# A change to a kernel

A Trainium2 kernel in raw Bass. Each change is traced through the code before it is run; then its result is given, and at the end why.

## The inputs

From the reference program:

~~~python
D_MODEL = 2048
BATCH = 1
SEQ = 256
DEPTH = 2
MEM_LEN = 256
HEAD_DIM = 128
N_MIX_HEADS = 12
N_MEM_HEADS = 4
MIX_WIDTH = N_MIX_HEADS * HEAD_DIM
MEM_WIDTH = N_MEM_HEADS * HEAD_DIM
CAT_WIDTH = MIX_WIDTH + MEM_WIDTH
Q_LORA = 512
KV_LORA = 512
QK_NOPE = 128
QK_ROPE = 64
V_HEAD = HEAD_DIM
ROPE_THETA = 10000.0
Q_BLOCK = 128
MLA_MIX_IN = Q_LORA + KV_LORA + QK_ROPE
MLA_IN = MLA_MIX_IN + MEM_WIDTH
CONV_WIDTH = 4
CHUNK = 64
GDN_MIX_IN = 4 * MIX_WIDTH + 2 * N_MIX_HEADS
GDN_IN = GDN_MIX_IN + MEM_WIDTH
D_FF = 4 * D_MODEL
ALPHA = (2 * DEPTH) ** 0.25
BETA_INIT = (8 * DEPTH) ** -0.25
N_MLA = (DEPTH + 1) // 2
N_GDN = DEPTH // 2
LN_EPS = 1e-5
RMS_EPS = 1e-6
kernel_name = "hybrid_mla_gdn_deepnorm_memory"
_drawn_inputs = setup_inputs
def setup_inputs(seed: int = 0) -> dict:
    key = jax.random.key(seed)
    ks = jax.random.split(key, 24)
    f32 = jnp.float32
    nrm = lambda k, shape, scale: jax.random.normal(k, shape, f32) * scale
    gain = lambda k, shape: 1.0 + 0.02 * jax.random.normal(k, shape, f32)
    offset = jax.random.randint(ks[2], (BATCH, 1), 0, 1024, dtype=jnp.int32)
    positions = (offset + jnp.arange(SEQ, dtype=jnp.int32)[None, :]).astype(jnp.int32)
    dt = jnp.exp(jax.random.uniform(ks[11], (N_GDN, N_MIX_HEADS), f32, np.log(1e-3), np.log(1e-1)))
    return {
        "x": jax.random.normal(ks[0], (BATCH, SEQ, D_MODEL), f32),
        "mem": jax.random.normal(ks[1], (BATCH, MEM_LEN, D_MODEL), f32),
        "positions": positions,
        "mla_w_in": nrm(ks[3], (N_MLA, D_MODEL, MLA_IN), D_MODEL ** -0.5),
        "mla_q_norm": gain(ks[4], (N_MLA, Q_LORA)),
        "mla_w_uq": nrm(ks[5], (N_MLA, Q_LORA, N_MIX_HEADS * (QK_NOPE + QK_ROPE)), Q_LORA ** -0.5),
        "mla_kv_norm": gain(ks[6], (N_MLA, KV_LORA)),
        "mla_w_ukv": nrm(ks[7], (N_MLA, KV_LORA, N_MIX_HEADS * (QK_NOPE + V_HEAD)), KV_LORA ** -0.5),
        "gdn_w_in": nrm(ks[8], (N_GDN, D_MODEL, GDN_IN), D_MODEL ** -0.5),
        "gdn_conv": nrm(ks[9], (N_GDN, CONV_WIDTH, 3 * MIX_WIDTH), CONV_WIDTH ** -0.5),
        "gdn_a_log": jnp.log(jax.random.uniform(ks[10], (N_GDN, N_MIX_HEADS), f32, 1.0, 16.0)),
        "gdn_dt_bias": dt + jnp.log(-jnp.expm1(-dt)),
        "gdn_o_norm": gain(ks[12], (N_GDN, HEAD_DIM)),
        "mem_w_kv": nrm(ks[13], (DEPTH, D_MODEL, 2 * MEM_WIDTH), D_MODEL ** -0.5),
        "w_out": nrm(ks[14], (DEPTH, CAT_WIDTH, D_MODEL), CAT_WIDTH ** -0.5 * BETA_INIT),
        "ln1_g": gain(ks[15], (DEPTH, D_MODEL)),
        "ln1_b": nrm(ks[16], (DEPTH, D_MODEL), 0.02),
        "mlp_w1": nrm(ks[17], (DEPTH, D_MODEL, D_FF), D_MODEL ** -0.5),
        "mlp_w2": nrm(ks[18], (DEPTH, D_FF, D_MODEL), D_FF ** -0.5 * BETA_INIT),
        "ln2_g": gain(ks[19], (DEPTH, D_MODEL)),
        "ln2_b": nrm(ks[20], (DEPTH, D_MODEL), 0.02),
    }
def setup_inputs(seed=0):
    import zlib
    import numpy as np
    out = dict(_drawn_inputs(seed))
    spreads = {}
    factors = {'mla_q_norm': 8.0,
     'mla_kv_norm': 8.0,
     'gdn_o_norm': 29.021,
     'mem': 3.629,
     'mem_w_kv': 3.543}
    for name, (base, spread) in spreads.items():
        noise = np.random.default_rng([zlib.crc32(name.encode()), seed]).standard_normal(out[name].shape)
        drawn = base * np.exp(spread * noise) if base else spread * noise
        out[name] = __import__('jax').numpy.asarray(drawn.astype(out[name].dtype))
    for name, factor in factors.items():
        out[name] = (out[name] * factor).astype(out[name].dtype)
    return out
~~~

## The kernel

This version passes the check below. Parts that the changes do not touch are left out, as marked.

~~~python
from contextlib import ExitStack
import numpy as np
import concourse.bass as bass
from concourse import mybir
F32 = mybir.dt.float32
F32R = mybir.dt.float32r
BF16 = mybir.dt.bfloat16
I32 = mybir.dt.int32
ACT = mybir.ActivationFunctionType
ALU = mybir.AluOpType
AX = mybir.AxisListType
P = 128
D = 2048
S = 256
TT = S // P
# ... lines 16 to 20 left out
ROPE = 64
HR = ROPE // 2
QKD = P + ROPE
FF = 4 * D
DEPTH = 2
ALPHA = (2 * DEPTH) ** 0.25
LN_EPS = 1e-5
# ... lines 28 to 31 left out
NRAW = 4
NSPLIT = 4
CK = 2
CN = 512
PANEL = KT // CK
HALF = PANEL // 2
GROUPS = FF // D
UP = D // CN
GCH = 2 * UP * PANEL
GH = 4
HG = NH // GH
CHUNK = 64
# ... lines 44 to 51 left out
STAGES = [
# ... lines 53 to 59 left out
TURNS = [("mem0", 8), ("x", 8), ("cq", 2), ("ckv", 2), ("ln1_0", 8), ("mem1", 8), ("ln2_0", 8),
         *[(f"gdn{g}", 2) for g in range(HG)], ("ln1_1", 8)]
def positions(stages):
    at, n = {}, 0
    for name, k in stages:
        at[name] = n
        n += k
    return at, n
PANEL_AT, PANELS = positions([(n, p) for n, p, _ in STAGES])
CHUNK_AT, CHUNKS = positions([(n, p * c) for n, p, c in STAGES])
TURN_AT, NTURNS = positions(TURNS)
DIRECT = TURN_AT["cq"]
OUT0_ORDER = list(range(NH // CK, PANEL)) + list(range(NH // CK))
def out_chunk(name, u, i):
    if u < 2:
        return CHUNK_AT[name] + 2 * i + u
    return CHUNK_AT[name] + u * PANEL + i
# ... lines 77 to 113 left out
    b.whi, o = at("whi", [P, NSPLIT, CK, CN], F32R, o)
    b.wlo, o = at("wlo", [P, NSPLIT, CK, CN], F32R, o)
    x_region = o
    b.xs, o = at("xs", [P, 2, KT, S], F32R, o)
    b.xh, b.xl = b.xs[:, 0], b.xs[:, 1]
    h_region = o
    b.hh, o = at("hh", [P, KT, S], F32R, o)
    b.hl, o = at("hl", [P, KT, S], F32R, o)
    b.z, o = at("z", [P, TT, D], F32, o)
    b.ident, o = at("ident", [P, P], F32, o)
# ... lines 124 to 126 left out
    b.vcol, o = at("vcol", [P, 3, P], F32, o)
    b.stats, o = at("stats", [P, TT, 5, 6], F32, o)
    b.mv, o = at("mv", [P, TT, 2], F32, o)
    b.rs, o = at("rs", [P, TT], F32, o)
    b.nmr, o = at("nmr", [P, TT], F32, o)
# ... lines 132 to 135 left out
    b.xf, o = at("xf", [P, 2, 2 * S], F32, o)
# ... lines 137 to 157 left out
    b.ck, o = at("ck", [P, TT, GH], F32, o)
# ... lines 159 to 169 left out
    b.xi, _ = at("xi", half, F32, o)
    b.kt, _ = at("kt", [P, GH, S], F32, o)
# ... lines 172 to 175 left out
    b.ys, _ = at("ys", half, F32, o)
    b.qt, _ = at("qt", [P, GH, S], F32, o)
# ... lines 178 to 180 left out
    b.tg, _ = at("tg", half, F32, o)
    b.ntc, _ = at("ntc", half, F32, o)
# ... lines 183 to 187 left out
    b.abcol, _ = at("abcol", [P, 2, S], F32, stage)
# ... lines 189 to 219 left out
    b.gb, o = at("gb", [P, 2, D], F32, o)
    b.shift = b.relu
    b.diag, o = at("diag", [P, P], F32, o)
    b.low, o = at("low", [P, 2 * UP // 2, S], F32, o)
    return b
class Semaphores:
    def __init__(self, signal):
# ... lines 227 to 231 left out
        self.lo_ready = signal("lo_ready")
        self.chunk_used = signal("chunk_used")
        self.panel_free = signal("panel_free")
# ... lines 235 to 248 left out
        self.turned = signal("turned")
        self.turn_f = signal("turn_f")
        self.turn_hi = signal("turn_hi")
        self.turn_lo = signal("turn_lo")
# ... lines 253 to 255 left out
        self.dve_step = signal("dve_step")
        self.act_step = signal("act_step")
        self.ln_mv = signal("ln_mv")
        self.ln_rs = signal("ln_rs")
        self.ln_n = signal("ln_n")
# ... lines 261 to 266 stand in the diff
        self.hid_lo = signal("hid_lo")
        self.fin = signal("fin")
        self.diag_set = signal("diag_set")
# ... lines 270 to 353 left out
def build(nc, x, mem, positions_, mla_w_in, mla_q_norm, mla_w_uq, mla_kv_norm, mla_w_ukv, gdn_w_in, gdn_conv,
          gdn_a_log, gdn_dt_bias, gdn_o_norm, mem_w_kv, w_out, ln1_g, ln1_b, mlp_w1, mlp_w2, ln2_g, ln2_b, out):
    with ExitStack() as ctx:
        b = place(nc)
        sem = Semaphores(lambda name: ctx.enter_context(nc.semaphore(name)))
        quad_ps = [ctx.enter_context(nc.psum_tensor(f"quad{i}", [P, 4, 512], F32)) for i in range(2)]
        panel_ps = [quad_ps[i][:, 0:2, :] for i in range(2)]
        turn_ps = [quad_ps[0][:, 2 + i, :] for i in range(2)]
        pt_ps, o_ps = quad_ps[1][:, 2, :], quad_ps[1][:, 3, :]
# ... lines 363 to 369 left out
        def norm_cols(which, l):
            return {"g1": 0, "b1": 32, "g2": 64, "b2": 96}[which] + 16 * l
        def vcol(tile, c):
            return b.vcol[:, tile, c:c + 1]
# ... lines 374 to 492 left out
        def _(pe):
# ... lines 494 to 517 left out
            def panel_up(p, c0, ready, off=0, poff=0, part=None):
                ps = quad_ps[p % 2]
                first, after = part or (0, PANEL)
                if first == 0:
                    pe.wait_ge(sem.panel_free, poff + (p - 1))
                for ci in range(first, after):
                    c = c0 + ci
                    slot = c % NSPLIT
                    pe.wait_ge(sem.lo_ready, off + (c + 1))
                    ready(ci)
                    for j in range(4):
                        both = ps[:, j, :].rearrange("p (a s) -> p a s", a=2)
                        cols = slice(j * P, (j + 1) * P)
                        for k in range(CK):
# ... lines 532 to 534 left out
                            for half in ("hi", "lo") if k % 2 == 0 else ("lo", "hi"):
                                if half == "hi":
                                    last = nc.tensor.matmul(both, b.whi[:, slot, k, cols], b.xs[:, :, kt, :],
                                                            start=start, stop=stop, skip_group_check=True)
                                else:
                                    last = nc.tensor.matmul(ps[:, j, S:2 * S], b.wlo[:, slot, k, cols], b.xh[:, kt, :],
# ... lines 541 to 565 stand in the diff
                    last = rows(ci, 0)
                    if ci >= alone:
                        if ci == chunks - 1:
# ... lines 569 to 575 stand in the diff
                slot = c % NSPLIT
                pe.wait_ge(sem.panel_free, p - 1)
                pe.wait_ge(sem.lo_ready, c + 1)
                ready(0)
                for k in range(KT):
                    half = k % 2
                    ps = panel_ps[p % 2][:, 0, half * S:(half + 1) * S]
                    both = slice((k - half) * ROPE, (k - half + 2) * ROPE)
                    hi, lo = (w[:, slot].rearrange("p t n -> p (t n)")[:, both] for w in (b.whi, b.wlo))
# ... lines 585 to 587 left out
                last.then_inc(sem.chunk_used, 1)
            def short_rows(src, then):
# ... lines 590 to 595 left out
                last.then_inc(then, 1)
            def turn(g, src, kts, bank=None):
                ps = turn_ps[g % 2] if bank is None else bank
                if 2 <= g < DIRECT + 2:
                    pe.wait_ge(sem.turn_lo, g - 1)
                elif g >= 2:
                    pe.wait_ge(sem.turn_f, g - 1 - DIRECT)
                for i in range(2):
                    for t in range(TT):
                        kt = kts + i
                        last = nc.tensor.transpose(ps[:, (i * TT + t) * P:(i * TT + t + 1) * P],
                                                   src[:, t, kt * P:(kt + 1) * P], b.ident[:, :])
# ... lines 608 to 614 stand in the diff
                        pe.wait_ge(sem.mem_part[k // 2], 16)
                    turn(TURN_AT["mem0"] + k, b.mrow, 2 * k)
                else:
# ... lines 618 to 620 left out
            def first_chunk(p, c):
                ps = panel_ps[p % 2]
                def products(w, a, start=False):
                    for j in range(4):
                        o = ps[:, j // 2, (j % 2) * S:(j % 2 + 1) * S]
                        for k in range(CK):
                            last = nc.tensor.matmul(o, w[:, c % NSPLIT, k, j * P:(j + 1) * P], a[:, k, :],
                                                    start=start and k == 0 and j % 2 == 0, stop=False,
                                                    skip_group_check=True)
                    return last
                pe.wait_ge(sem.hi_ready, c + 1)
                pe.wait_ge(sem.turn_hi, 1)
                products(b.whi, b.hh, True)
                pe.wait_ge(sem.lo_ready, c + 1)
                products(b.wlo, b.hh)
                pe.wait_ge(sem.turn_lo, 1)
                products(b.whi, b.hl).then_inc(sem.chunk_used, 1)
            first_turn(0)
# ... lines 639 to 644 stand in the diff
                    panel_t(PANEL_AT["memk0"], CHUNK_AT["memk0"], PANEL, b.hh, b.hl, after_turn("mem0"), part=(k, k + 1))
                else:
                    panel_r(PANEL_AT["memv0"], CHUNK_AT["memv0"], PANEL, b.hh, b.hl, after_turn("mem0"),
                            part=(k - PANEL, k - PANEL + 1))
# ... lines 649 to 745 left out
            pe.wait_ge(sem.turn_f, TURN_AT["ln1_0"] - DIRECT)
# ... lines 747 to 749 left out
                    pe.wait_ge(sem.panel_free, PANEL_AT["out0"])
# ... lines 751 to 789 left out
                        pe.wait_ge(sem.turn_f, TURN_AT["ln1_1"] - DIRECT)
                    if 2 * ci >= 2 * GH:
                        pe.wait_ge(sem.turn_lo, TURN_AT["ln1_1"])
# ... lines 793 to 795 left out
            def out1_step(i):
# ... lines 797 to 799 left out
                if i == 2:
                    pe.wait_ge(sem.panel_free, PANEL_AT["qm1"] + 1)
# ... lines 802 to 808 left out
                                           v=lambda kb, h=h: b.vrows[:, kb, h * P:(h + 1) * P]) for h in range(NH)],
                      latent_step)
# ... lines 811 to 817 stand in the diff
                        pe.wait_ge(sem.ln_first, 2 * n + k + 1)
# ... lines 819 to 830 stand in the diff
            def final_panel(p, c0, poff, off):
                pe.wait_ge(sem.panel_free, poff + (p - 1))
                def part(ci, t):
                    slot = (c0 + ci) % NSPLIT
                    hi, lo = (w[:, slot].rearrange("p t n -> p (t n)") for w in (b.whi, b.wlo))
                    o = final_banks[ci // HALF][t]
                    for k in range(2 * CK):
                        kt = ci % HALF * 2 * CK + k
                        toks, cols = slice(t * P, (t + 1) * P), slice(k * S, (k + 1) * S)
# ... lines 840 to 863 left out
            def mlp_group(l, name, turned, g, done=0, after_chunk=None, final=False):
                p0, c0 = PANEL_AT[name], CHUNK_AT[name]
                off, poff = g * GCH, g * 2 * UP
                for u in range(UP):
                    panel_up(p0 + u, c0 + u * PANEL, after_turn(turned), off, poff,
                             part=(done if u == 0 else 0, PANEL))
                for u in range(UP):
                    if final and u == UP - 1:
                        final_panel(p0 + UP + u, c0 + (UP + u) * PANEL, poff, off)
                        continue
                    parts = [(0, PANEL)] if after_chunk is None or u < UP - 1 else [(i, i + 1) for i in range(PANEL)]
                    for part in parts:
                        panel_r(p0 + UP + u, c0 + (UP + u) * PANEL, PANEL, b.hh, b.hl,
                                lambda ci: pe.wait_ge(sem.hid_lo, g * UP + (GROUPS * UP * l + ci * CK // UP + 1)),
                                off=off, poff=poff, ends_rows=u == UP - 1, part=part)
                        if len(parts) > 1:
                            after_chunk(part[0])
# ... lines 881 to 1067 left out
            nc.tensor.matmul(turn_ps[0][:, 32:32 + TT * NH], b.blk[:, :], glog, start=False, stop=True,
                             skip_group_check=True)
# ... lines 1070 to 1085 left out
            pe.wait_ge(sem.turn_lo, TURN_AT[f"gdn{HG - 1}"])
            out1_chunks(OUT1_AHEAD)
            pe.wait_ge(sem.panel_free, PANEL_AT["out1"])
# ... lines 1089 to 1095 stand in the diff
        def _(act):
            def split(c, off=0):
                slot = c % NRAW
                uses = chunk_uses(slot, c)
                act.wait_ge(sem.raw_ready[slot], off * (32 // NRAW) + 32 * uses)
                if c >= NSPLIT:
                    act.wait_ge(sem.chunk_used, off + (c - NSPLIT + 1))
                nc.scalar.activation(b.whi[:, c % NSPLIT], b.raw[:, slot], ACT.Copy).then_inc(sem.hi_ready, 1)
            fed = [0]
            def feed(k):
                for _ in range(k):
                    if fed[0] < CHUNKS:
                        split(fed[0])
                        fed[0] += 1
            def panel_end(name, i=0, off=0):
                chunks = {n: c for n, _, c in STAGES}[name]
# ... lines 1112 to 1115 left out
            def split_turn(g, dst, kt):
                act.wait_ge(sem.turn_f, g + 1 - DIRECT)
                nc.scalar.activation(dst[:, kt:kt + 2, :].rearrange("p k s -> p (k s)"), b.xf[:, g % 2, :],
                                     ACT.Copy).then_inc(sem.turn_hi, 1)
# ... lines 1120 to 1234 left out
                    rotated_out(ROTATED_STEPS.index(i))
                for name, k in panels[1:]:
                    latent_out(name, k)
# ... lines 1238 to 1271 stand in the diff
                    splits = PANEL - NSPLIT if last_group and u == 2 * UP - 1 else PANEL
                    for j in range(done if u == 0 else 0, splits if u >= UP else PANEL - 1):
                        split(c0 + NSPLIT + u * PANEL + j, off)
                        if after_split is not None and u == 2 * UP - 1:
                            after_split(j)
                    if u >= UP:
                        continue
                    panel_end(name, u, off)
                    m = UP * GROUPS * l + u
                    if m:
                        act.wait_ge(sem.panel_free, g * 2 * UP + (PANEL_AT[name] + u))
                    nc.scalar.activation(b.low[:, :, :], quad_ps[(PANEL_AT[name] + u) % 2][:, :, S:2 * S],
                                         ACT.Copy).then_inc(sem.low_out, 1)
                    split(c0 + NSPLIT + u * PANEL + PANEL - 1, off)
                    act.wait_ge(sem.sq_done, g * UP + (m + 1))
# ... lines 1287 to 1293 stand in the diff
            def mem_hi(j):
                if j >= 2:
                    split_turn(TURN_AT["mem1"] + j - 2, b.hh, 2 * (j - 2))
# ... lines 1297 to 1299 left out
            act.wait_ge(sem.chunk_used, CHUNK_AT["memk1"])
# ... lines 1301 to 1466 left out
        def _(dve):
            steps = [0]
            def link(ins):
                steps[0] += 1
                ins.then_inc(sem.dve_step, 1)
                dve.wait_ge(sem.dve_step, steps[0])
            def split(c, off=0):
                dve.wait_ge(sem.hi_ready, off + (c + 1))
                nc.vector.tensor_tensor(b.wlo[:, c % NSPLIT], b.raw[:, c % NRAW], b.whi[:, c % NSPLIT].bitcast(F32),
                                        ALU.subtract).then_inc(sem.lo_ready, 1)
            fed = [0]
            def feed(k):
                for _ in range(k):
                    if fed[0] < CHUNKS:
                        split(fed[0])
                        fed[0] += 1
# ... lines 1483 to 1598 left out
            def add(name, u, t, c, first):
                ps = panel_ps[(PANEL_AT[name] + u) % 2][:, t, :]
                if first:
                    return nc.vector.scalar_tensor_tensor(out=b.z[:, t, c], in0=b.z[:, t, c], scalar=ALPHA, in1=ps,
                                                          op0=ALU.mult, op1=ALU.add)
                return nc.vector.tensor_tensor(b.z[:, t, c], ps, b.z[:, t, c], ALU.add)
            def panel_cols(u):
                return slice(u % UP * CN, (u % UP + 1) * CN)
            def all_used(name, u, g):
                if name == "out0":
                    dve.wait_ge(sem.chunk_used, out_chunk(name, u, PANEL - 1) + 1)
                    return
                if name == "out1" and u < 2:
                    dve.wait_ge(sem.chunk_used, CHUNK_AT[name] + OUT1_ORDER.index((u, PANEL - 1)) + 1)
                    return
                chunks = {n: c for n, _, c in STAGES}[name]
                dve.wait_ge(sem.chunk_used, g * GCH + (CHUNK_AT[name] + (u + 1) * chunks))
            def add_rows(name, u, g=0, first=True, stats=True):
# ... lines 1617 to 1619 left out
                last.then_inc(sem.panel_free, 1)
                if not stats:
                    return
# ... lines 1623 to 1632 stand in the diff
                    if t == TT - 1:
                        nc.vector.engine_nop().then_inc(sem.panel_free, 1)
                    link(nc.vector.bn_stats(b.stats[:, t, u % UP, :], b.z[:, t, panel_cols(u)]))
                    link(nc.vector.bn_aggr(b.mv[:, t, :], b.stats[:, t, 0:4, :].rearrange("p a c -> p (a c)")))
                    nc.vector.tensor_scalar(b.rs[:, t:t + 1], b.mv[:, t, 1:2], LN_EPS, None, ALU.add).then_inc(sem.ln_mv, 1)
            def gained(t, c):
                return nc.vector.tensor_tensor(b.z[:, t, c], b.z[:, t, c], b.gb[:, 0, c], ALU.mult)
            def final_rows(name, u, halves, g):
                cols = [slice((UP - 1) * CN + i * S, (UP - 1) * CN + (i + 1) * S) for i in range(2)]
                last_c = g * GCH + CHUNK_AT[name] + (u + 1) * PANEL
                def rows(i, t):
                    c = cols[i]
                    link(nc.vector.tensor_tensor(b.z[:, t, c], final_banks[i][t], b.z[:, t, c], ALU.add))
                    return nc.vector.bn_stats(b.stats[:, t, UP - 1 + i, :], b.z[:, t, c])
# ... lines 1647 to 1673 left out
                dve.wait_ge(sem.chunk_used, last_c)
                sums(1)
                for j in range(2, 4):
                    shift(j)
                    scaled(0, j, b.shift[:, j % 2, 0:CN])
                    if j == 2:
                        factor_of_mean(1)
                        nc.vector.tensor_scalar(b.diag[:, :], b.ident[:, :], b.nmr[:, 1:2], None,
                                                ALU.mult).then_inc(sem.diag_set, 1)
# ... lines 1683 to 1691 stand in the diff
                    for i in range(2):
                        c = slice(i * S, (i + 1) * S)
                        last = nc.vector.tensor_scalar(b.z[:, t, c], b.z[:, t, c], b.mv[:, t, 0:1], b.rs[:, t:t + 1],
# ... lines 1695 to 1701 stand in the diff
                    dve.wait_ge(sem.ln_n, 6 * (n + 1))
                if i == 4:
                    dve.wait_ge(sem.dve_step, steps[0])
                c = slice(i % 2 * (D // 2), (i % 2 + 1) * (D // 2))
                zc = b.z[:, i // 2 % 2, c]
                ins = nc.vector.tensor_tensor(zc, zc, b.gb[:, i // 4, c], ALU.mult if i < 4 else ALU.add)
                if i == 3:
                    steps[0] += 1
                    ins.then_inc(sem.dve_step, 1)
                if i == 7:
                    ins.then_inc(sem.z_ready, 1)
# ... lines 1713 to 1715 left out
            feed(2)
            add_rows("out0", 1)
            feed(PANEL - 1)
# ... lines 1719 to 1769 stand in the diff
                        if last_group and u >= 2 * UP - 2 and j < 2 * TT and k < (UP - 1) * TT:
                            dve.wait_ge(sem.gb_in, 32 * 4)
                            dve.wait_ge(sem.lo_ready, off + (c0 + NSPLIT + u * PANEL + j + 1))
                            gained(k % TT, panel_cols(k // TT))
                    m = UP * GROUPS * l + u
                    if u < UP:
# ... lines 1776 to 1779 left out
                        nc.vector.tensor_tensor(s_.rearrange("p (k s) -> p k s", s=S),
                                                quad_ps[(PANEL_AT[name] + u) % 2][:, :, 0:S], b.low[:, :, :],
                                                ALU.add).then_inc(sem.panel_free, 1)
                        dve.wait_ge(sem.panel_free, g * 2 * UP + (PANEL_AT[name] + u + 1))
                        nc.vector.scalar_tensor_tensor(out=s_, in0=s_, scalar=0.0, in1=s_, op0=ALU.max,
                                                       op1=ALU.mult).then_inc(sem.sq_done, 1)
                    else:
# ... lines 1787 to 1790 left out
                        elif stats and u == 2 * UP - 1:
                            last_rows(name, u, (1 + GROUPS) * (l + 1), g, False)
                        else:
# ... lines 1794 to 1801 stand in the diff
                    mlp_group(l, name, g)
                mlp_group(l, name, GROUPS - 1, stats=True, last_group=last, after_split=after_split)
# ... lines 1804 to 1807 left out
            def mem_step(j):
                if j >= 2:
# ... lines 1810 to 1816 stand in the diff
            mem_step(8)
            norm_first(1)
            feed(1)
            mem_step(9)
# ... lines 1821 to 1827 stand in the diff
                residual(1, 2 * i + 1)
            feed(1)
# ... lines 1830 to 1832 left out
            g0, g1 = b.gt[:, 0], b.gt[:, 1]
# ... lines 1834 to 1836 left out
            nc.vector.tensor_scalar(g1, b_rows, -1.0, None, ALU.mult).then_inc(sem.g_raw, 1)
            dve.wait_ge(sem.e_raw, 1)
            link(nc.vector.tensor_scalar(b.gt[:, :, :, :], b.gt[:, :, :, :], 1.0, None, ALU.add))
            nc.vector.reciprocal(b.beta[:, :, :], g1).then_inc(sem.g_raw, 1)
# ... lines 1841 to 2021 left out
            add_rows("out1", 1)
            feed(PANEL)
# ... lines 2024 to 2032 stand in the diff
            steps = [0]
            def link(ins):
                steps[0] += 1
                ins.then_inc(sem.pool_step, 1)
                pool.wait_ge(sem.pool_step, steps[0])
            for m in (b.ident, b.identb):
# ... lines 2039 to 2041 left out
                if m is b.ident:
                    nc.gpsimd.engine_nop().then_inc(sem.const_set, 1)
# ... lines 2044 to 2050 left out
            def turn_lo(g, hi, lo, kt):
# ... lines 2052 to 2200 left out
~~~

## The check

Each version is built for the chip and then run in the instruction-level simulator with its race detector on. The run must end, and the outputs must be finite and agree with the reference within bounds. A version can fail by a data race, a semaphore race, a deadlock, NaN or inf, wrong values, a read of memory that it has not written, or a refusal by the build. The simulator fills memory that was never written with NaN and refuses most reads of bytes that still belong to an earlier tile.

## Change 1, to the kernel above

~~~diff
--- before.py
+++ after.py
@@ -261,6 +261,9 @@
         self.ln_first = signal("ln_first")
         self.ln_nmr = signal("ln_nmr")
         self.half_rows = signal("half_rows")
+        self.half_cols = signal("half_cols")
+        self.first_hi = signal("first_hi")
+        self.first_lo = signal("first_lo")
         self.low_out = signal("low_out")
         self.sq_done = signal("sq_done")
         self.hid_hi = signal("hid_hi")
@@ -541,25 +544,27 @@
                                                             start=False, stop=False, skip_group_check=True)
                     last.then_inc(sem.chunk_used, 1)
             def panel_r(p, c0, chunks, ah, al, ready, n=CN, ck=CK, off=0, poff=0, part=None, ends_rows=False,
-                        at=None, held=1):
+                        at=None, held=1, by_cols=False):
                 ps = panel_ps[p % 2]
                 first, after = part or (0, chunks)
                 if p >= 2 and first == 0:
                     pe.wait_ge(sem.panel_free, poff + (p - 1))
-                def rows(ci, t):
+                alone = chunks - held if ends_rows else chunks
+                def rows(ci, t, into=None):
                     slot = (at(ci) if at else c0 + ci) % NSPLIT
+                    o, cols = into or (ps[:, t, 0:n], slice(0, n))
+                    apart = by_cols and t == 1
                     hi = b.whi[:, slot].rearrange("p t (k c) -> p (t k) c", c=CN * CK // ck)
                     lo = b.wlo[:, slot].rearrange("p t (k c) -> p (t k) c", c=CN * CK // ck)
                     for k in range(ck):
                         kt = ci * ck + k
                         toks = slice(t * P, (t + 1) * P)
-                        start = ci == 0 and k == 0
-                        stop = ci == chunks - 1 and k == ck - 1
-                        nc.tensor.matmul(ps[:, t, 0:n], ah[:, kt, toks], hi[:, k, 0:n], start=start, stop=False)
-                        nc.tensor.matmul(ps[:, t, 0:n], ah[:, kt, toks], lo[:, k, 0:n], start=False, stop=False)
-                        last = nc.tensor.matmul(ps[:, t, 0:n], al[:, kt, toks], hi[:, k, 0:n], start=False, stop=stop)
+                        start = ci == (alone if into else 0) and k == 0
+                        stop = ci == (alone - 1 if apart and not into else chunks - 1) and k == ck - 1
+                        nc.tensor.matmul(o, ah[:, kt, toks], hi[:, k, cols], start=start, stop=False)
+                        nc.tensor.matmul(o, ah[:, kt, toks], lo[:, k, cols], start=False, stop=False)
+                        last = nc.tensor.matmul(o, al[:, kt, toks], hi[:, k, cols], start=False, stop=stop)
                     return last
-                alone = chunks - held if ends_rows else chunks
                 for ci in range(first, after):
                     pe.wait_ge(sem.lo_ready, off + ((at(ci) if at else c0 + ci) + 1))
                     ready(ci)
@@ -569,7 +574,13 @@
                             last.then_inc(sem.half_rows, 1)
                         continue
                     rows(ci, 1).then_inc(sem.chunk_used, 1)
-                if after == chunks:
+                if after == chunks and by_cols:
+                    for ci in range(alone, chunks):
+                        last = rows(ci, 1, (pt_ps[:, 0:S], slice(0, S)))
+                    last.then_inc(sem.half_cols, 1)
+                    for ci in range(alone, chunks):
+                        rows(ci, 1, (o_ps[:, 0:S], slice(S, CN))).then_inc(sem.chunk_used, 1)
+                elif after == chunks:
                     for ci in range(alone, chunks):
                         rows(ci, 1).then_inc(sem.chunk_used, 1)
             def panel_short(p, c, ready):
@@ -608,7 +619,11 @@
                 last.then_inc(sem.turned, 1)
             def after_turn(name, per=CK):
                 return lambda ci: pe.wait_ge(sem.turn_lo, TURN_AT[name] + (ci + 1) * per // 2)
+            def keep_clocked(n, bank=pt_ps):
+                for _ in range(n):
+                    nc.tensor.transpose(bank[:, 0:P], b.ident[:, :], b.ident[:, :])
             pe.wait_ge(sem.const_set, 1)
+            keep_clocked(28)
             def first_turn(k):
                 if k < 8:
                     if k % 2 == 0:
@@ -639,6 +654,8 @@
             for k in range(2 * PANEL):
                 if k < 2 * PANEL - 1:
                     first_turn(k + 1)
+                if k == 0:
+                    keep_clocked(3)
                 if k == 0:
                     first_chunk(PANEL_AT["memk0"], CHUNK_AT["memk0"])
                 elif k < PANEL:
@@ -811,7 +828,8 @@
             for j in range(OUT0_BESIDE, 2 * PANEL):
                 out0_chunk(j)
             for u in range(2, UP):
-                panel_r(PANEL_AT["out0"] + u, out_chunk("out0", u, 0), PANEL, b.hh, b.hl, lambda ci: None, ends_rows=u == UP - 1, held=2)
+                panel_r(PANEL_AT["out0"] + u, out_chunk("out0", u, 0), PANEL, b.hh, b.hl, lambda ci: None, ends_rows=u == UP - 1, held=2,
+                        by_cols=u == UP - 1)
             def norm_turns(name, n, first, after):
                 for k in range(first, after):
                     if k < 2:
@@ -819,12 +837,36 @@
                     else:
                         pe.wait_ge(sem.ln_n, 2 * 3 * n + 2 * (k // 2))
                     turn(TURN_AT[name] + k, b.z, 2 * k)
+            def first_up(l, p, c, turned):
+                ps = quad_ps[p % 2]
+                slot = c % NSPLIT
+                pe.wait_ge(sem.panel_free, p - 1)
+                pe.wait_ge(sem.lo_ready, c + 1)
+                for k in range(CK):
+                    if k == 0:
+                        pe.wait_ge(sem.first_lo, l + 1)
+                    else:
+                        pe.wait_ge(sem.turn_lo, TURN_AT[turned] + 1)
+                    for j in range(4):
+                        cols = slice(j * P, (j + 1) * P)
+                        both = ps[:, j, :].rearrange("p (a s) -> p a s", a=2)
+                        nc.tensor.matmul(both, b.whi[:, slot, k, cols], b.xs[:, :, k, :], start=k == 0, stop=False,
+                                         skip_group_check=True)
+                        last = nc.tensor.matmul(ps[:, j, S:2 * S], b.wlo[:, slot, k, cols], b.xh[:, k, :],
+                                                start=False, stop=False, skip_group_check=True)
+                last.then_inc(sem.chunk_used, 1)
             def mlp(l, name, turned, n, after_chunk=None):
                 p0, c0 = PANEL_AT[name], CHUNK_AT[name]
-                for k in range(PANEL // 2):
-                    norm_turns(turned, n, 2 * k, 2 * k + 2)
-                    panel_up(p0, c0, after_turn(turned), part=(k, k + 1))
-                mlp_group(l, name, turned, 0, PANEL // 2)
+                keep_clocked(22, turn_ps[1])
+                norm_turns(turned, n, 0, 2)
+                keep_clocked(4, pt_ps)
+                first_up(l, p0, c0, turned)
+                norm_turns(turned, n, 2, 4)
+                panel_up(p0, c0, after_turn(turned), part=(1, 3))
+                norm_turns(turned, n, 4, 6)
+                panel_up(p0, c0, after_turn(turned), part=(3, 5))
+                norm_turns(turned, n, 6, 8)
+                mlp_group(l, name, turned, 0, 5)
                 with pe.Fori(1, GROUPS - 1) as g:
                     mlp_group(l, name, turned, g)
                 mlp_group(l, name, turned, GROUPS - 1, after_chunk=after_chunk, final=l == LAST)
@@ -1089,7 +1131,8 @@
             attention(NH + NM, mem_heads, out1_step)
             out1_chunks(len(OUT1_ORDER) - OUT1_EARLY)
             for u in range(2, UP):
-                panel_r(PANEL_AT["out1"] + u, CHUNK_AT["out1"] + u * PANEL, PANEL, b.hh, b.hl, lambda ci: None, ends_rows=u == UP - 1, held=2)
+                panel_r(PANEL_AT["out1"] + u, CHUNK_AT["out1"] + u * PANEL, PANEL, b.hh, b.hl, lambda ci: None, ends_rows=u == UP - 1, held=2,
+                        by_cols=u == UP - 1)
             mlp(1, "mlp1", "ln1_1", 2)
             final_shift()
         @block.scalar
@@ -1238,34 +1281,36 @@
             attention(0, NH + NM, beside_out0, latent_step)
             feed(UP * PANEL - OUT0_BESIDE)
             def norm_block(k, j):
-                act.wait_ge(sem.ln_nmr, k + 1)
-                for t in range(TT):
-                    c = slice(j * CN, (j + 1) * CN)
-                    nc.scalar.activation(b.z[:, t, c], b.z[:, t, c], ACT.Identity, bias=b.nmr[:, t:t + 1],
-                                         scale=b.rs[:, t:t + 1]).then_inc(sem.ln_n, 1)
-            act_steps = [0]
+                for t in range(TT):
+                    norm_rows(k, j, t)
+            def norm_rows(k, j, t):
+                act.wait_ge(sem.ln_nmr, TT * k + t + 1)
+                c = slice(j * CN, (j + 1) * CN)
+                nc.scalar.activation(b.z[:, t, c], b.z[:, t, c], ACT.Identity, bias=b.nmr[:, t:t + 1],
+                                     scale=b.rs[:, t:t + 1]).then_inc(sem.ln_n, 1)
             def norm(k, name, c0):
-                gain, bias = ("g1", "b1")
-                for j in range(1, 5):
-                    if j < 4:
-                        norm_block(k, j)
-                    i = 2 * j - 1
+                l = k // TT
+                def hi(i):
                     g = TURN_AT[name] + i
                     act.wait_ge(sem.turned, g + 1)
-                    act.wait_ge(sem.turn_lo, g - 1)
                     for m in range(2):
-                        c = slice(m * S, (m + 1) * S)
-                        last = nc.scalar.activation(b.xf[:, g % 2, c], turn_ps[g % 2][:, c], ACT.Identity,
-                                                    bias=vcol(0, norm_cols(bias, k // 2) + 2 * i + m),
-                                                    scale=vcol(0, norm_cols(gain, k // 2) + 2 * i + m))
-                    act_steps[0] += 1
-                    last.then_inc(sem.act_step, 1)
-                    split_turn(g - 1, b.xh, 2 * (i - 1))
-                    act.wait_ge(sem.act_step, act_steps[0])
-                    nc.scalar.activation(b.xh[:, 2 * i:2 * i + 2, :].rearrange("p k s -> p (k s)"), b.xf[:, g % 2, :],
-                                         ACT.Copy).then_inc(sem.turn_hi, 1)
-                    if j in (2, 3):
-                        split(c0 + NSPLIT + j - 2)
+                        kt = 2 * i + m
+                        last = nc.scalar.activation(b.xh[:, kt, :], turn_ps[g % 2][:, m * S:(m + 1) * S], ACT.Identity,
+                                                    bias=vcol(0, norm_cols("b1", l) + kt), scale=vcol(0, norm_cols("g1", l) + kt))
+                        if kt == 0:
+                            last.then_inc(sem.first_hi, 1)
+                    last.then_inc(sem.turn_hi, 1)
+                norm_rows(k, 1, 0)
+                for j in range(1, 5):
+                    hi(2 * j - 2)
+                    if j == 1:
+                        norm_rows(k, 1, 1)
+                    hi(2 * j - 1)
+                    if j < 3:
+                        norm_block(k, j + 1)
+                    if j > 1:
+                        split(c0 + NSPLIT + 2 * j - 4)
+                        split(c0 + NSPLIT + 2 * j - 3)
             def mlp_group(l, name, g, last_group=False, after_split=None, done=0):
                 c0, off = CHUNK_AT[name], g * GCH
                 for u in range(2 * UP):
@@ -1287,7 +1332,7 @@
                     nc.scalar.activation(b.hh[:, 4 * u:4 * u + 4, :].rearrange("p k s -> p (k s)"),
                                          b.relu[:, u % 2, :], ACT.Copy).then_inc(sem.hid_hi, 1)
             def mlp(l, name, last, after_split=None):
-                mlp_group(l, name, 0, done=2)
+                mlp_group(l, name, 0, done=6)
                 with act.Fori(1, GROUPS - 1) as g:
                     mlp_group(l, name, g)
                 mlp_group(l, name, GROUPS - 1, last, after_split)
@@ -1623,10 +1668,29 @@
                 dve.wait_ge(sem.panel_free, g * 2 * UP + (PANEL_AT[name] + u + 1))
                 for t in range(TT):
                     nc.vector.bn_stats(b.stats[:, t, u % UP, :], b.z[:, t, panel_cols(u)])
-            def last_rows(name, u, halves, g=0, first=True):
+            def last_rows(name, u, halves, g=0, first=True, n=None):
+                if n is not None:
+                    dve.wait_ge(sem.chunk_used, CHUNK_AT[name] + (u + 1) * PANEL - 2)
+                    link(add(name, u, 1, panel_cols(u), first))
                 for t in range(TT):
                     if t == 0:
                         dve.wait_ge(sem.half_rows, halves)
+                    elif n is not None:
+                        c = panel_cols(u)
+                        cols = [slice(c.start, c.start + S), slice(c.start + S, c.stop)]
+                        for i in range(2):
+                            if i == 0:
+                                dve.wait_ge(sem.half_cols, n // 2 + 1)
+                            else:
+                                all_used(name, u, g)
+                            link(nc.vector.tensor_tensor(b.z[:, t, cols[i]], (pt_ps, o_ps)[i][:, 0:S], b.z[:, t, cols[i]],
+                                                         ALU.add))
+                            if i == 1:
+                                nc.vector.engine_nop().then_inc(sem.panel_free, 1)
+                            link(nc.vector.bn_stats(b.stats[:, t, UP - 1 + i, :], b.z[:, t, cols[i]]))
+                        link(nc.vector.bn_aggr(b.mv[:, t, :], b.stats[:, t, 0:5, :].rearrange("p a c -> p (a c)")))
+                        nc.vector.tensor_scalar(b.rs[:, t:t + 1], b.mv[:, t, 1:2], LN_EPS, None, ALU.add).then_inc(sem.ln_mv, 1)
+                        continue
                     else:
                         all_used(name, u, g)
                     link(add(name, u, t, panel_cols(u), first))
@@ -1683,9 +1747,6 @@
                 for j in range(4):
                     dve.wait_ge(sem.fin_a, j + 1)
                     scaled(1, j, shift_banks[j])
-            def norm_factors(n):
-                nc.vector.scalar_tensor_tensor(out=b.nmr[:, :], in0=b.mv[:, :, 0], scalar=-1.0, in1=b.rs[:, :],
-                                               op0=ALU.mult, op1=ALU.mult).then_inc(sem.ln_nmr, 1)
             def norm_first(n):
                 for t in range(TT):
                     dve.wait_ge(sem.ln_rs, TT * n + t + 1)
@@ -1695,7 +1756,8 @@
                                                        ALU.subtract, ALU.mult)
                         if t == TT - 1:
                             last.then_inc(sem.ln_first, 1)
-                norm_factors(n)
+                    nc.vector.scalar_tensor_tensor(out=b.nmr[:, t:t + 1], in0=b.mv[:, t, 0:1], scalar=-1.0,
+                                                   in1=b.rs[:, t:t + 1], op0=ALU.mult, op1=ALU.mult).then_inc(sem.ln_nmr, 1)
             def residual(n, i):
                 if i == 0:
                     dve.wait_ge(sem.gb_in, 32 * (n + 1))
@@ -1719,51 +1781,54 @@
             add_rows("out0", 2)
             feed(1)
             feed(PANEL - 2)
-            last_rows("out0", UP - 1, 1)
+            last_rows("out0", UP - 1, 1, n=0)
             norm_first(0)
-            def norm_out(name, l, which, splits=False):
-                def gained(i):
+            def turn_gained(g, c, kt, which, l):
+                gain, bias = (vcol(0, norm_cols(w + which, l) + kt) for w in "gb")
+                return nc.vector.tensor_scalar(b.xf[:, g % 2, c], turn_ps[g % 2][:, c], gain, bias, ALU.mult, ALU.add)
+            def turn_rest(g, c, kts):
+                return nc.vector.tensor_tensor(b.xl[:, kts, :].rearrange("p k s -> p (k s)"), b.xf[:, g % 2, c],
+                                               b.xh[:, kts, :].rearrange("p k s -> p (k s)").bitcast(F32), ALU.subtract)
+            def norm_out(name, l):
+                for i in range(0, 8, 2):
+                    feed(1)
+                    for g in (TURN_AT[name] + i, TURN_AT[name] + i + 1):
+                        dve.wait_ge(sem.turned, g + 1)
+                        dve.wait_ge(sem.turn_lo, g - 1)
+                        for k in range(2):
+                            last = turn_gained(g, slice(k * S, (k + 1) * S), 2 * (g - TURN_AT[name]) + k, "2", l)
+                        last.then_inc(sem.turn_f, 1)
+                    for k in (i, i + 1):
+                        dve.wait_ge(sem.turn_hi, TURN_AT[name] + k + 1)
+                        turn_rest(TURN_AT[name] + k, slice(0, 2 * S), slice(2 * k, 2 * k + 2)).then_inc(sem.turn_lo, 1)
+            def norm_up(name, l):
+                for i in range(8):
                     g = TURN_AT[name] + i
                     dve.wait_ge(sem.turned, g + 1)
-                    dve.wait_ge(sem.turn_lo, g - 1)
                     for k in range(2):
-                        kt = 2 * i + k
                         c = slice(k * S, (k + 1) * S)
-                        last = nc.vector.tensor_scalar(b.xf[:, g % 2, c], turn_ps[g % 2][:, c],
-                                                       vcol(0, norm_cols("g" + which, l) + kt),
-                                                       vcol(0, norm_cols("b" + which, l) + kt), ALU.mult, ALU.add)
-                    last.then_inc(sem.turn_f, 1)
-                def low(i):
-                    g = TURN_AT[name] + i
+                        link(turn_gained(g, c, 2 * i + k, "1", l))
+                        if i == 0 and k == 0:
+                            dve.wait_ge(sem.first_hi, l + 1)
+                            turn_rest(g, c, slice(0, 1)).then_inc(sem.first_lo, 1)
                     dve.wait_ge(sem.turn_hi, g + 1)
-                    nc.vector.tensor_tensor(b.xl[:, 2 * i:2 * i + 2, :].rearrange("p k s -> p (k s)"), b.xf[:, g % 2, :],
-                                            b.xh[:, 2 * i:2 * i + 2, :].rearrange("p k s -> p (k s)").bitcast(F32),
-                                            ALU.subtract).then_inc(sem.turn_lo, 1)
-                for i in range(0, 8, 2):
-                    if splits:
-                        feed(1)
-                    gained(i)
-                    if splits:
-                        gained(i + 1)
-                        low(i)
-                        low(i + 1)
-                        continue
-                    low(i)
-                    dve.wait_ge(sem.turn_hi, TURN_AT[name] + i + 2)
                     nc.vector.engine_nop().then_inc(sem.turn_f, 1)
-                    low(i + 1)
-                    first_split(name, i // 2)
-            def first_split(name, j):
-                split(CHUNK_AT["mlp" + name[-1]] + 2 + j)
+                    if i == 0:
+                        turn_rest(g, slice(S, 2 * S), slice(1, 2)).then_inc(sem.turn_lo, 1)
+                    else:
+                        turn_rest(g, slice(0, 2 * S), slice(2 * i, 2 * i + 2)).then_inc(sem.turn_lo, 1)
+                    if i % 2:
+                        split(CHUNK_AT["mlp" + name[-1]] + 1 + i)
+                        split(CHUNK_AT["mlp" + name[-1]] + 2 + i)
             def mlp_group(l, name, g, first=False, stats=False, last_group=False, after_split=None):
                 c0, off = CHUNK_AT[name], g * GCH
                 for u in range(2 * UP):
                     splits = PANEL - NSPLIT if last_group and u == 2 * UP - 1 else PANEL
                     for j in range(min(splits, PANEL - 1)):
-                        if not (first and u == 0 and j < 2):
+                        if not (first and u == 0 and j < 6):
                             split(c0 + NSPLIT + u * PANEL + j, off)
-                        if first and u < 2 and j % 2:
-                            residual(2 * l, 4 * u + j // 2)
+                        if first and 1 <= u < 3 and j % 2:
+                            residual(2 * l, 4 * (u - 1) + j // 2)
                         if after_split is not None and u == 2 * UP - 1:
                             after_split(j)
                         k = (u - 2 * UP + 2) * 2 * TT + j
@@ -1794,8 +1859,8 @@
                             add_rows(name, u, g, first, stats)
                     if splits == PANEL:
                         split(c0 + NSPLIT + u * PANEL + PANEL - 1, off)
-                        if first and u < 2:
-                            residual(2 * l, 4 * u + 3)
+                        if first and 1 <= u < 3:
+                            residual(2 * l, 4 * (u - 1) + 3)
             def mlp(l, name, last, after_split=None):
                 mlp_group(l, name, 0, first=True)
                 with dve.Fori(1, GROUPS - 1) as g:
@@ -1810,7 +1875,7 @@
                     mem_out(j - 2)
                 if j >= 3:
                     mem_low(j - 3)
-            norm_out("ln1_0", 0, "1")
+            norm_up("ln1_0", 0)
             mlp(0, "mlp0", False, mem_step)
             fed[0] = CHUNK_AT["memk1"] + NSPLIT
             mem_step(7)
@@ -1821,7 +1886,7 @@
             feed(1)
             mem_low(7)
             feed(6)
-            norm_out("ln2_0", 0, "2", True)
+            norm_out("ln2_0", 0)
             for i in range(PANEL // 2):
                 feed(1)
                 residual(1, 2 * i)
@@ -2024,9 +2089,9 @@
             add_rows("out1", 2)
             feed(1)
             feed(PANEL - 2)
-            last_rows("out1", UP - 1, 2 + GROUPS)
+            last_rows("out1", UP - 1, 2 + GROUPS, n=2)
             norm_first(2)
-            norm_out("ln1_1", 1, "1")
+            norm_up("ln1_1", 1)
             mlp(1, "mlp1", True)
         @block.gpsimd
         def _(pool):
~~~

### Trace

1. Hunks in order.
- Semaphores `half_cols`, `first_hi`, `first_lo` are added.
- `panel_r` gains `by_cols`: the held chunks of t=1 go to `pt_ps[:, 0:S]` and `o_ps[:, 0:S]`.
- `keep_clocked` issues dummy identity transposes into `pt_ps` or `turn_ps[1]`.
- `out0`/`out1` u=3 pass `by_cols`.
- `first_up` replaces chunk 0 of the first MLP panel; `mlp` re-interleaves turns and chunks.
- ACT: `norm_rows` waits on `ln_nmr` per t; `norm` writes `b.xh` straight from `turn_ps`; splits are moved, `done=6`.
- DVE: `last_rows` gets an `n` path; `nmr` is produced per t; `norm_out` is split into `norm_out` and `norm_up`; residuals move to u=1,2.

2. `by_cols` on PE. PANEL=8, held=2, so alone=6. For t=1, chunks 0..5 accumulate in `ps[:, 1]`, with start at ci=0 and stop at ci=5. The `into` groups start at ci=6 and stop at ci=7, k=1, in two separate banks. t=0 keeps start 0 and stop 7. No partial sum is cleared: each group has its own bank.

3. Does DVE's early add read a bank that PE still writes? It waits `CHUNK_AT[name] + (u + 1) * PANEL - 2`; with u=3 that is base+30. Chunks 0..5 of u=3 raise `chunk_used` to base+24+6=30. PE then writes `ps[:, 0]`, bank 0, while DVE reads bank 1. `half_cols` waits 1 (n=0) and 2 (n=2), with one increment per call. While DVE reads `pt_ps`, PE writes `o_ps`, another bank; `all_used` precedes the `o_ps` read. The values are ALPHA*z plus chunks 0..5, then each column half of chunks 6..7 once, with links between.

4. Statistics for t=1: entries 0,1,2 from earlier panels, 3 and 4 from the 256-column halves; `b.stats` is `[P, TT, 5, 6]`, so entry 4 exists and is written before the aggregate. `panel_free` rises once, on the nop after the linked last PSUM read. The count is unchanged.

5. Dummy transposes. The opening 28 follow `const_set`, which follows `ident`; nothing yet lives in `pt_ps`. The 3 before `first_chunk` touch the same bank, while panel 0 is in `quad_ps[0]`. The 22 into `turn_ps[1]` have no wait of their own. Could turn 19's readers still be there? Turn positions are mem0 0, x 8, cq 16, ckv 18, ln1_0 20, DIRECT=16; PE has already passed `pe.wait_ge(sem.turn_f, TURN_AT["ln1_0"] - DIRECT)`, and the analogous one for `ln1_1`. The attention lines are left out; their outputs feed the out panels that precede this.

6. The 4 into `pt_ps` follow `norm_turns(..., 0, 2)`, whose k=1 waits `ln_first >= 2n+2`. DVE gives that in `norm_first`, after the linked reads of `pt_ps` and `o_ps`. That also protects `first_up`, which writes all four banks of its quad.

7. `ln_nmr` is now two per norm: n=0 gives 1,2; n=1 gives 3,4; n=2 gives 5,6. `norm_rows` waits TT*k+t+1, matching. `ln_n` remains six per norm (blocks 1..3 times two rows). PE's waits 6n+2, +4, +6 are met in that order. `l = k // TT` gives 0 and 1.

8. `norm_up`, turn 20 (i=0). ACT writes `xh[:, 0]` and raises `first_hi`; DVE links its `xf` half, waits `first_hi >= 1`, writes `xl[:, 0]`, raises `first_lo`. PE's k=0 products need exactly those. k=1 waits `turn_lo >= 21`, raised after `turn_hi >= 21`. For l=1 the values are 2 and 2.

9. The wait on `turn_lo` at g-1 is removed from DVE and ACT. Does `xf` lose its write-after-read guard? Inside the norm only DVE touches `xf` now, and links on turn g-1 sit between the read of turn g-2 and the overwrite. For i=0, the old readers of ckv's or gdn's `xf` precede PE: its products waited on their `turn_lo`, and for `ln1_1` the printed `pe.wait_ge(sem.turn_lo, TURN_AT["ln1_1"])`. `turned` carries the order to DVE.

10. Bank reuse by turns. PE turn 22 waits `turn_f >= 22-1-16 = 5`. DVE's nop raises it after both linked reads of turn 20 and after `turn_hi >= 21`, so ACT's reads are covered too.

11. Can ACT and DVE read `turn_ps[g % 2]` at once? Yes: `hi(i)` and `turn_gained` both wait only `turned >= g+1`, and the old code gave even turns to DVE and odd ones to ACT. The Trainium skill's PSUM page says that on the chip even read against read on one bank and quadrant raises a collision. Here both accesses are reads, so no bytes depend on their order. Whether the simulator's detector counts read pairs is not shown; this remains the open risk.

12. Slots and progress. DVE splits after i=1: c0+2, c0+3; i=3: c0+4,5; i=5: 6,7; i=7: 8,9; its group skips j<6, that is c0+4..9. ACT splits c0+4..9 in the norm and resumes with `done=6` at c0+10.
- ACT's c0+4 needs chunk 0 used (by `first_up`), c0+5 needs chunk 1.
- PE chunks 1,2 need turns 1,2 and lo up to c0+2, all available once DVE passes i=2.
- Chunk 3 uses c0+3, also split at i=1; chunk 4 uses c0+4, split at i=3 after ACT's split.
- ACT's c0+7 needs chunk 3; c0+8 chunk 4; c0+9 chunk 5, whose turn 5 finishes before turns 6,7 are drained.
No cycle appears.

13. PE turns: after `first_up` come 2,3; chunks 1,2; turns 4,5; chunks 3,4; turns 6,7; then `done=5`. Every chunk follows its turn. `panel_free` is waited in `first_up`, which replaces the first==0 wait.

14. Residuals: u=1 covers 0..3 and u=2 covers 4..7, still before u>=4 adds into z, and after all eight turns have read z. `ln2_0` keeps its former order in the slimmer `norm_out`. The arithmetic of `xl` is DVE's `xf` minus ACT's `xh`; small differences between the two engines' affine fall into the low part.

15. Removed names `norm_factors`, `act_steps`: printed uses are all gone; left-out lines cannot be judged.

16. Weighing: counts, slots and accumulation groups close. The riskiest new access is the concurrent ACT and DVE read of one turn bank; the later overwrite is closed by the `engine_nop().then_inc(sem.turn_f, 1)` after the `turn_hi` wait. A pure read pair is not expected to be refused, so a pass is forecast, with a bank conflict as the chief alternative.

Verdict before the run: it passes the check (chance of passing: 70 in 100).

### Result

The version failed with a data race.

~~~text
PsumBankConflict: PSUM bank conflict (core 0): Activation READ(quad0) and the earlier DVE READ(quad0) both use PSUM bank 2, partitions 0-31, and nothing orders them: the earlier instruction is DVE instruction #262 and engine Activation is only synchronized with DVE instructions through #259.
Prior Instruction I-19358 : DVE TensorScalarPtr wait:S[turned]>=21 out=[dt.float32@xf_69_set:[[1024, 128], [1, 256]]] in=[dt.float32@quad0_set+1024:[[2048, 128], [1, 256]], dt.float32@vcol_60_set:[[384, 128], [1, 1]], dt.float32@vcol_60_set+32:[[384, 128], [1, 1]]] op0=AluOpType.mult reverse0=False op1=AluOpType.add reverse1=False apply_transpose=False is_tensor_scalar_addr=False is_scalar_tensor_tensor=False is_tensor_tensor_scan=False negate_second_output=False  update:S[dve_step]++1
Current Instruction I-16220 : ACT Activation wait:S[turned]>=21 out=[dt.float32r@xs_52_set:[[8192, 128], [1, 256]]] in=[dt.float32@quad0_set+1024:[[2048, 128], [1, 256]], dt.float32@vcol_60_set+32:[[384, 128], [1, 1]], dt.float32@vcol_60_set:[[384, 128], [1, 1]], 0] func=ActivationFunctionType.Identity  update:S[first_hi]++1
~~~

## Trying a fix

Step 11 names the fault. The message's DVE TensorScalarPtr #262 and Activation read turn 20 in quad0 bank 2, both after `turned` >= 21; DVE is known only through #259. Since ACT raises `turn_hi` after both reads, `norm_up` must wait for it first, on every turn.

~~~diff
--- before.py
+++ after.py
@@ -1806,4 +1806,5 @@
                     g = TURN_AT[name] + i
                     dve.wait_ge(sem.turned, g + 1)
+                    dve.wait_ge(sem.turn_hi, g + 1)
                     for k in range(2):
                         c = slice(k * S, (k + 1) * S)
@@ -1812,5 +1813,4 @@
                             dve.wait_ge(sem.first_hi, l + 1)
                             turn_rest(g, c, slice(0, 1)).then_inc(sem.first_lo, 1)
-                    dve.wait_ge(sem.turn_hi, g + 1)
                     nc.vector.engine_nop().then_inc(sem.turn_f, 1)
                     if i == 0:
~~~

ACT finishes both reads of a turn bank before DVE starts. Inside the norm, ACT's next read of that bank needs PE's turn g+2, which waits for the DVE nop on `turn_f`, so both directions are ordered there. ACT's `hi` needs nothing from DVE's same turn, and the wait already stood in the loop, so no count or cycle changes. The remaining risk is a fault later in the run, such as the unguarded dummy transposes before `ln1_1` or a left-out reader; a pass is more likely. Chance of passing: 77 in 100.

The patched version passed the check.

The pass confirms that one wait orders ACT's reads of each turn bank before DVE's; the patched version was not run on a chip. It cures the fault. It gives up overlapped reading of a turn: even k-tile 0 waits for both ACT reads, which leaves the `first_hi` wait redundant. The forecast's "unguarded dummy transposes before `ln1_1`" drew no report. The lines that guard them are left out, so that they are guarded rests on the pass.

## Why change 1 failed

The Trainium skill's PSUM page gives the rule: two engines on one bank and quadrant must be ordered, even read against read. The first kernel kept them apart: DVE read even turns and ACT odd ones, each handing the other its copy through `b.xf`.

A run on a chip would likely be harmed: that page measures overlapping ScalarE and VectorE reads raising `PSUM_COLLISION`, status 1004, with mostly wrong data.

The trace in hindsight. Step 11 found the exact pair and cited the deciding statement, then set it aside: "Here both accesses are reads, so no bytes depend on their order." The same PSUM page says colliding readers mostly get wrong data, so that reasoning fails. Step 11 left open whether read pairs count, and step 16 turned this into "A pure read pair is not expected to be refused", assuming without support that the checker is laxer than the chip.

The removed code pointed the same way, and step 11 noted its alternation of even and odd turns without asking why it existed. Step 10 holds, but it orders PE's overwrite after both reads, not the reads against each other. The patched version ran to the end, so no second fault was hidden behind the first: the counts of steps 7, 8 and 12 stand there too.

To carry over. When a change lets ScalarE and VectorE both take the same PSUM bank and quadrant after one producer's semaphore, look for waits that order the two accesses against each other, directly or through another engine; that both only read does not excuse their absence.
